# A change to a kernel

A Trainium2 kernel in Tile. Each change is traced through the code before it is run; then its result is given, and at the end why.

## The inputs

From the reference program:

~~~python
D_MODEL = 1024
BATCH = 1
SEQ = 512
DEPTH = 2
CHUNK = 64
QBLOCK = 128
N_A = DEPTH // 2
N_B = DEPTH - N_A
FOX_HEADS = 16
FOX_HEAD_DIM = 64
FOX_WIDTH = FOX_HEADS * FOX_HEAD_DIM
MLA_HEADS = 16
MLA_NOPE = 128
MLA_ROPE = 64
MLA_V = 128
KV_LORA = 256
Q_LORA = 768
ROPE_THETA = 10000.0
D_FF = 2816
CONV_W = 3
EPS = 1e-6
N_EVEN = (DEPTH + 1) // 2
N_ODD = DEPTH // 2
NSA_HEADS = 8
HEAD_DIM = 64
KV_GROUPS = 2
HEADS_PER_GROUP = NSA_HEADS // KV_GROUPS
N_BRANCH = 3
CMP_BLOCK = 32
CMP_STRIDE = 16
CMP_HIDDEN = 128
SEL_BLOCK = 64
SEL_TOPK = 8
WINDOW = 512
Q_BLOCK = 128
FORCE_BONUS = 1e4
NEG = -1e30
POOL_WIDTH = D_MODEL // 2
POOL_WINDOWS = (2, 4, 8, 16)
POOL_GROUPS = len(POOL_WINDOWS)
POOL_GROUP_DIM = POOL_WIDTH // POOL_GROUPS
NSA_WIDTH = NSA_HEADS * HEAD_DIM
KV_WIDTH = KV_GROUPS * HEAD_DIM
GATE_WIDTH = NSA_HEADS * N_BRANCH
IN_WIDTH = NSA_WIDTH + N_BRANCH * 2 * KV_WIDTH + GATE_WIDTH + POOL_WIDTH
MIX_WIDTH = NSA_WIDTH + POOL_WIDTH
CONV_WIDTH = 31
def setup_inputs(seed=0):
    out = dict(first_inputs(seed))
    for name, value in second_inputs(seed + 1).items():
        if name != "x":
            out[name + "_2"] = value
    return out
def setup_inputs(seed=0):
    import zlib
    import numpy as np
    out = dict(_drawn_inputs(seed))
    spreads = {}
    factors = {'fox_norm': 8.0,
     'kv_in_norm': 8.0,
     'kv_norm': 8.0,
     'mla_norm': 8.0,
     'q_norm': 8.0,
     'ffn_norm': 4.072,
     'ffn_conv_b': 8.0,
     'cmp_pos_k_2': 22.455,
     'conv_b_pw1_2': 5.916,
     'conv_b_dw_2': 3.107,
     'conv_ln_b_2': 6.224,
     'conv_b_pw2_2': 3.853}
    for name, (base, spread) in spreads.items():
        noise = np.random.default_rng([zlib.crc32(name.encode()), seed]).standard_normal(out[name].shape)
        drawn = base * np.exp(spread * noise) if base else spread * noise
        out[name] = __import__('jax').numpy.asarray(drawn.astype(out[name].dtype))
    for name, factor in factors.items():
        out[name] = (out[name] * factor).astype(out[name].dtype)
    return out
~~~

## The kernel

This version passes the check below. Parts that the changes do not touch are left out, as marked.

~~~python
from contextlib import ExitStack
import numpy as np
import concourse.bass as bass
import concourse.tile as tile
from concourse import mybir
from concourse._compat import with_exitstack
F32 = mybir.dt.float32
F32R = mybir.dt.float32r
AF = mybir.ActivationFunctionType
OP = mybir.AluOpType
AX = mybir.AxisListType
PSUM = bass.MemoryType.PSUM
P = 128
T = 512
D = 1024
NC8 = D // P
NQ = T // P
HT = T // 2
FF = 2816
HF = FF // P
RAW = 1024
NEGM = -1e30
EPS = 1e-6
_INS = [
# ... lines 25 to 31 left out
_VECS = {}
def _blocks(w, col_sets):
    k = w.shape[0] // P
    r = w.reshape(k, P, w.shape[1])
    return np.ascontiguousarray(
        np.stack([r[:, :, c].transpose(1, 0, 2).reshape(P, -1) for c in col_sets])
    )
def _cols(*starts, n=P):
    return np.concatenate([np.arange(s, s + n) for s in starts])
def _pad_rows(a, rows=P):
    out = np.zeros((rows, a.shape[1]), a.dtype)
    out[: a.shape[0]] = a
    return out
def _lay_out(i):
# ... lines 46 to 49 left out
    at = 0
    def add(name, a):
        nonlocal at
        _VECS[name] = (at, a.shape[1])
        at += a.shape[1]
        vec.append(_pad_rows(a))
    def fm(v):
        return v.reshape(-1, P).T
# ... lines 58 to 84 left out
    def per_tile(w):
        return _blocks(w, [_cols(m * P) for m in range(w.shape[1] // P)])
    def pairs(w, half):
        return _blocks(w, [_cols(j * P + s) for j in range(half // P) for s in (0, half)])
    w = g["w_fox_in"][0]
# ... lines 90 to 140 left out
    for j, n, _ in CONV_ON:
# ... lines 142 to 157 left out
    o["c_rope"] = np.ascontiguousarray(
        np.concatenate([np.tile(cs, (4, 1)), np.concatenate([-sn, sn, -sn, sn])], axis=1).astype(f)
# ... lines 160 to 167 left out
    o["c_inv"] = np.tile(
# ... lines 169 to 171 left out
PRIO_DMA = 300
PRIO_W = 100
CONV_V = .55
CONV_ON = [(0, 0, 0), (1, 0, 30), (2, 0, 0), (3, 0, 13), (4, 0, 0), (5, 31, 0), (6, 31, 0), (7, 31, 0)]
CHAINS = 4
STEP_G = 2400.0
NT_F = 2
NT_N = 2
X_AT = (0, 1, 2)
ON_N = (1, 3)
ON_NV = (0,)
CT = (1, 2)
R1 = 4000.0
R2 = 4000.0
EDGE_F = 2.5
EDGE_M = 2.5
EDGE_N = 3.0
UQ = "u0 u1 u2 y0 u3 y1 p0 y2 y3 p1"
LN_V = 2
LN_AT = (13, 19, 24)
PW_AT = (3, 6, 10)
class _Fill:
    def __init__(self, due=0.0):
        self.q = []
        self.due = 0.0
        self.left = due
        self.done = {"prep": 0, "scores": 0, "values": 0}
    def push(self, name, gen, at=None, gate=None):
        self.q.insert(len(self.q) if at is None else at, (name, gen, gate))
    def run(self, ns):
        self.due += ns
        while self.due > 0:
# ... lines 204 to 211 left out
            except StopIteration:
                self.q.remove(task)
    def share(self, part):
        self.run(max(self.left, 0.0) * part)
    def _all(self, gen):
        for step in gen:
            self.left -= step
    def need(self, name):
        for task in [t for t in self.q if t[0] == name]:
            self._all(task[1])
            self.q.remove(task)
    def drain(self):
        while self.q:
            self._all(self.q.pop(0)[1])
@with_exitstack
def _body(ctx, tc, a, out):
    nc = tc.nc
    V, S, G, PE = nc.vector, nc.scalar, nc.gpsimd, nc.tensor
    cp = ctx.enter_context(tc.tile_pool(name="cp", bufs=1))
    wp = ctx.enter_context(tc.tile_pool(name="wp", bufs=3))
    xp = ctx.enter_context(tc.tile_pool(name="xp", bufs=1))
    tp = ctx.enter_context(tc.tile_pool(name="tp", bufs=1))
    ps = ctx.enter_context(tc.tile_pool(name="ps", bufs=8, space=PSUM))
    def phase(name):
        return tc.tile_pool(name=name, bufs=1, reuse_waits="tile")
    def bank(name="acc"):
        return ps.tile([P, T], F32, tag="ps", name=name)
    def narrow(pool, n, dt=F32, line=128, **kw):
        return pool.tile([P, -(-n // line) * line], dt, **kw)[:, :n]
    nvec = a["vecs"].shape[1]
    vecs = narrow(cp, nvec, line=32, name="vecs")
    x = xp.tile([P, NC8, T], F32, name="x")
    xs = [xp.tile([P, NC8, T], F32R, name="xs" + s) for s in "hl"]
    gg = narrow(cp, NC8, line=32, name="gg")
    mhalf = narrow(cp, NQ, line=32, name="mhalf")
    ident = cp.tile([P, P], F32, name="ident")
    nc.sync.dma_start(vecs[:, :NC8], a["vecs"][:, :NC8])
    def load_x():
        for c in range(NC8):
            nc.sync.dma_start(x[:, c], a["xt"][:, c * T : (c + 1) * T])
            if c in X_AT:
                yield
        nc.sync.dma_start(ident, a["c_ident"])
        nc.sync.dma_start(vecs[:, NC8:], a["vecs"][:, NC8:])
        yield
    ones = cp.tile([P, P], F32, name="ones")
    G.memset(ones, 1.0)
    G.memset(mhalf, -0.5)
    def vec(name, j, rows=P):
        o = _VECS[name][0] + j
        return vecs[:rows, o : o + 1]
    def bc(t):
        return t.bitcast(F32)
    def split(hi, lo, src, scale=None):
        if scale is None:
            return S.copy(hi, src), V.tensor_sub(lo, src, bc(hi))
        return (S.activation(hi, src, AF.Copy, scale=scale),
                V.scalar_tensor_tensor(lo, src, scale, bc(hi), op0=OP.mult, op1=OP.subtract))
    def load(src, k, ahead=PRIO_DMA, own=None):
        n = src.shape[-1]
        with tc.high_priority(offset=ahead):
            raw = wp.tile([P, RAW], F32, tag="raw", name="raw", bufs=3)
            nc.sync.dma_start(raw[:, :n], src)
        with tc.high_priority(offset=min(ahead, PRIO_W)):
            pool, name, kw = (own[0], own[1], {"bufs": own[2]}) if own else (wp, "", {})
            hi = pool.tile([P, RAW], F32R, tag=name + "hi", name=name + "hi", **kw)
            lo = pool.tile([P, RAW], F32R, tag=name + "lo", name=name + "lo", **kw)
            split(hi[:, :n], lo[:, :n], raw[:, :n])
        return [z[:, :n].rearrange("p (k c) -> p k c", k=k) for z in (hi, lo)]
    last_mm = [None]
    def mm3(acc, lh, ll, rh, rl, first, last):
        PE.matmul(acc, lh, rh, start=first, stop=False)
        PE.matmul(acc, lh, rl, start=False, stop=False)
        last_mm[0] = PE.matmul(acc, ll, rh, start=False, stop=last).ins
    def mm2(acc, w, rh, rl, first, last):
        PE.matmul(acc, w, rh, start=first, stop=False)
        PE.matmul(acc, w, rl, start=False, stop=last)
    def join(hi, lo, po):
        S.copy(hi, po[:64])
        V.tensor_sub(lo, po[:64], bc(hi))
        V.tensor_add(lo, bc(lo), po[64:])
    STEP = 3 * 216.0
    def lin(acc, w, act, ks, cols, first=True, last=True, w0=0):
        wh, wl = w
        ah, al = act
        for n, k in enumerate(ks):
            mm3(acc, wh[:, k - w0, cols], wl[:, k - w0, cols], ah[:, k], al[:, k],
                first and n == 0, last and n == len(ks) - 1)
            yield STEP
    def go(gen):
        for _ in gen:
            pass
    def sl(m, n=P):
        return slice(m * n, (m + 1) * n)
    class Stats:
        def __init__(self):
            self.s = None
            self.n = 0
        def add(self, src, on=None, scale=1.0, sum_on=None):
            self.n += 1
            if self.s is None:
                sq = tp.tile([P, T], F32, name="ssum", tag="ssum", bufs=2)
            else:
                sq = tp.tile([P, T], F32, name="sq", tag="sq", bufs=3)
# ... lines 316 to 323 left out
        def sums(self):
            pt = bank("pst")
            for i in range(NQ):
                PE.matmul(pt[:, i : i + 1], self.s[:, sl(i)], ones[:, 0:1], start=True, stop=True)
            return pt[:, :NQ]
    def rsqrt(dst, src, n, eps, cols=NQ):
        v = narrow(tp, NQ, line=16, name="var", tag="var", bufs=2)[:, :cols]
        V.tensor_scalar(v, src, 1.0 / n, eps, op0=OP.mult, op1=OP.add)
        G.tensor_tensor(dst, v, mhalf[:, :cols], op=OP.pow)
    last_t = [None]
    def wide(r, tiles=range(NQ)):
        pr = bank("pr")
        for i in tiles:
            last_t[0] = PE.transpose(pr[:, sl(i)], r[:, i : i + 1].to_broadcast([P, P]), ident).ins
        return pr
    def spread(r, pool, name):
        rb = pool.tile([P, T], F32, name=name, tag=name)
        S.copy(rb, wide(r))
        return rb
    class Norm:
        def __init__(self, st, n, pool, name, tiles=1):
            self.st, self.n, self.pool, self.name = st, n, pool, name
            self.left = tiles
            self.put_off = []
            self.t = self.b = None
        def step(self):
            if self.t is None:
                line = 16 if self.pool is rp else 64
                self.t = narrow(self.pool, NQ, line=line, name=self.name + "t", tag=self.name + "t", bufs=2)
                self.square(self.t)
            elif self.b is None:
                self.b = spread(self.t, self.pool, self.name)
                for f in self.put_off:
                    f()
                self.put_off = []
        def square(self, t):
            rsqrt(t, self.st.sums(), self.n, EPS)
        def tick(self):
            self.left -= 1
            if self.left <= 0:
                self.step()
        def after(self, f):
            if self.b is None:
                self.put_off.append(f)
            else:
                f()
        def force(self):
            self.step()
            self.step()
    def hl(pool, n, name, bufs=1):
        return [pool.tile([P, n, T], F32R, name=name + s, tag=name + s, bufs=bufs) for s in "hl"]
    rp = ctx.enter_context(tc.tile_pool(name="rp", bufs=1))
    def split_x(gname, dst=None, st=None, square_on=None):
        dst = dst or xs
        for c in range(NC8):
            last = split(dst[0][:, c], dst[1][:, c], x[:, c], vec(gname, c))
            if st is not None:
                st.add(x[:, c], square_on)
        return last
    def norm_in(gname, square_on=None, tiles=1):
        st = Stats()
        split_x(gname, None, st, square_on)
        return Norm(st, D, rp, "r", tiles)
    def add_x(c, acc):
        V.tensor_add(x[:, c], x[:, c], acc)
    def out_proj(name, act, nk, per, blocks, b0=0, k0=0, late=False):
# ... lines 390 to 406 left out
    own = [slice(0, 64), slice(64, P)]
    def stack_q(f, s, name, pool):
        t = pool.tile([P, T], F32R, name=name, tag=name)
        S.copy(t[own[s]], f[own[s]])
        V.tensor_sub(t[own[1 - s]], f[own[s]], bc(t[own[s]]))
        return t
    def stack_k(f, s, ka, kl):
        S.copy(ka[own[s]], f[own[s]])
        V.tensor_copy(ka[own[1 - s]], f[own[s]])
        V.tensor_sub(kl[own[s]], f[own[s]], bc(ka[own[s]]))
    class Head:
        def __init__(self, pool, score, mask, scale, value, done, rows_scale=None, po=None, on_s=(), on_v=()):
            self.__dict__.update(locals())
        def scores(self):
# ... lines 421 to 424 left out
            for i in range(NQ):
# ... lines 426 to 428 left out
                lg = pool.tile([P, n], F32, name=f"lg{i}", tag=f"lg{i}", bufs=2)
# ... lines 430 to 441 left out
        def transposes(self):
            self.pt = []
            for j in range(NQ):
                n = T - P * j
                pt = bank("pt")
                for i in range(j, NQ):
                    PE.transpose(pt[:, sl(i - j)], self.p[i][:, sl(j)], ident)
                ph = self.pool.tile([P, n], F32R, name=f"ph{j}", tag=f"ph{j}")
                pl = self.pool.tile([P, n], F32R, name=f"pl{j}", tag=f"pl{j}")
                split(ph, pl, pt[:, :n])
                self.pt.append((ph, pl))
        def values(self):
            po = self.po or [bank("po"), True]
            for j in range(NQ):
                v = self.value(j)
                first, last = po[1] and j == 0, self.done is not None and j == NQ - 1
                if len(v) == 2:
                    mm3(po[0][:, P * j :], *v, *self.pt[j], first, last)
                else:
                    mm2(po[0][:, P * j :], *v, *self.pt[j], first, last)
            po[1] = False
            if self.done is not None:
                self.done(po[0])
# ... lines 465 to 485 left out
    def fox():
        with ExitStack() as es:
            pool = es.enter_context(phase("f_x"))
            cm = pool.tile([P, T], F32, name="cm")
            qb = [pool.tile([P, T], F32R, name=f"qb{s}") for s in range(2)]
            kb = [pool.tile([P, T], F32R, name=f"kb{s}") for s in range(2)]
# ... lines 492 to 497 left out
            cum = pool.tile([16, 2, T], F32R, name="cum")
# ... lines 499 to 512 left out
            def forget():
                z = pool.tile([16, T], F32, name="z", tag="qf", bufs=4)
                z2 = pool.tile([16, T], F32, name="z2", tag="qf", bufs=4)
                V.tensor_mul(z, accs[0][:16], norm.b[:16])
                V.tensor_scalar(z, z, vec("b_f", 0, 16), -1.0, op0=OP.add, op1=OP.mult)
                S.activation(z2, z, AF.Abs)
                S.activation(z2, z2, AF.Exp, scale=-1.0)
                S.activation(z2, z2, AF.Ln, bias=1.0)
                V.scalar_tensor_tensor(z, z, 0.0, z2, op0=OP.max, op1=OP.add)
                V.tensor_tensor_scan(out=z2, data0=z, data1=z, initial=0.0, op0=OP.add, op1=OP.bypass)
                V.tensor_copy(cum[:, 0], z2)
                V.tensor_sub(cum[:, 1], z2, bc(cum[:, 0]))
            def qk_out(p, m, acc):
                f = pool.tile([P, T], F32, name="qf", tag="qf", bufs=4)
                if m == 0:
                    fs[p] = [f]
                    V.scalar_tensor_tensor(f, acc, 0.125, norm.b, op0=OP.mult, op1=OP.mult)
                else:
                    fs[p].append(f)
                    V.tensor_mul(f, acc, norm.b)
# ... lines 533 to 535 left out
            def v_task(c):
                v = vs[c] = pool.tile([P, NQ, 4, 2, 64], F32R, name="v", tag="v", bufs=2)
# ... lines 538 to 550 left out
            def qk_task(p):
                for m in range(2):
                    w = load(a["fox_qk"][2 * p + m], NC8)
                    acc = bank("pq")
                    yield from lin(acc, w, xs, range(NC8), sl(0))
                    qk_out(p, m, acc)
# ... lines 557 to 565 left out
            def prep(h):
# ... lines 567 to 572 left out
                ka = pool.tile([P, T], F32R, name=f"ka{s}", tag=f"ka{s}")
# ... lines 574 to 576 left out
                def score(acc, i, n):
                    PE.matmul(acc, qa[:, sl(i)], ka[:, :n], start=True, stop=False)
                    PE.matmul(acc, qb[s][:, sl(i)], kb[s][:, :n], start=False, stop=True)
                def value(j):
                    fill.need(("v", p // 2))
                    return [vs[p // 2][:, j, h % 4].rearrange("p z d -> p (z d)")]
                def done(po):
                    join(o[0][rw, p], o[1][rw, p], po)
# ... lines 585 to 588 left out
    def ffn(wi, wo, gname, convw, l):
        with phase(wi) as pool:
# ... lines 591 to 593 left out
            def evict(t, acc):
                j, m = divmod(t, 2)
                y = ys[m] = pool.tile([P, T], F32, name=f"y{m}", tag=f"y{m}", bufs=2)
                if convw:
                    u = pool.tile([P, T], F32, name="u", tag="u", bufs=2)
                    V.tensor_mul(u, acc, norm.b)
                    jj = j + HF * m
                    S.activation(y, u, AF.Identity, scale=vec(f"cw{l}2", jj), bias=vec(f"cb{l}", jj))
                    for sh in (1, 2):
                        V.scalar_tensor_tensor(y[:, sh:], u[:, : T - sh], vec(f"cw{l}{2 - sh}", jj), y[:, sh:],
                                               op0=OP.mult, op1=OP.add)
                else:
                    V.tensor_mul(y, acc, norm.b)
                if m == 1:
                    g, v = ys[0], ys[1]
                    S.activation(g, g, AF.Silu)
                    V.tensor_mul(g, g, v)
                    split(hs[0][:, j], hs[1][:, j], g)
# ... lines 612 to 623 left out
    def conv_ffn(l):
        ffn(f"ffn_in{l}", f"ffn_out{l}", f"ffn_norm{l}", True, l)
    def swiglu(l):
        ffn(f"swi_in{l}", f"swi_out{l}", f"ffn2_{l}", False, l)
    def mla():
        with ExitStack() as es:
# ... lines 630 to 632 left out
            kra = kp.tile([P, T], F32R, name="kra")
            krl = [kp.tile([P, T], F32R, name=f"krl{s}") for s in range(2)]
            for s in range(2):
                G.memset(bc(krl[s]), 0.0)
            cm = kp.tile([P, T], F32, name="cm")
            nc.sync.dma_start(cm, a["c_chunk"])
            cr = kp.tile([P, T], F32, name="cr")
            sr = kp.tile([P, T], F32, name="sr")
            def tables(rb):
                for n, t in enumerate((cr, sr)):
                    nc.sync.dma_start(t, a["c_rope"][:, sl(n, T)])
                    V.tensor_mul(t, t, rb)
            def rotate(acc, rows=P):
                sw = tp.tile([P, T], F32, name="sw", tag="sq", bufs=3)
                for b in range(0, rows, 64):
                    S.copy(sw[b : b + 32], acc[b + 32 : b + 64])
                    S.copy(sw[b + 32 : b + 64], acc[b : b + 32])
                t1 = tp.tile([P, T], F32, name="t1", tag="sq", bufs=3)
                V.tensor_mul(t1[:rows], acc[:rows], cr[:rows])
                V.tensor_mul(sw[:rows], sw[:rows], sr[:rows])
                V.tensor_add(t1[:rows], t1[:rows], sw[:rows])
                return t1
            with phase("m_x") as pool:
# ... lines 656 to 662 left out
                def low(acc, m, st, dst, gname):
                    f = pool.tile([P, T], F32, name="ckv", tag="qf", bufs=2)
                    V.tensor_mul(f, acc, norm.b)
                    st.add(f)
                    split(dst[0][:, m], dst[1][:, m], f, vec(gname, m))
                def rope_k(acc):
                    tables(norm.b)
                    f = rotate(acc, 64)
                    stack_k(f, 0, kra, krl[0])
                    V.tensor_copy(krl[1][64:], bc(krl[0][:64]))
# ... lines 673 to 695 left out
            def v_task(c):
                wh, wl = load(a["uv"][c], 2)
                v = vs[c] = [pool.tile([P, NQ, 256], F32R, name="v" + s, tag="v" + s, bufs=2) for s in "hl"]
                for i in range(NQ):
                    acc = bank("pv")
                    for k in range(2):
                        mm3(acc[:, :256], lat[0][:, k, sl(i)], lat[1][:, k, sl(i)], wh[:, k], wl[:, k],
                            k == 0, k == 1)
                        yield STEP / 2
                    split(v[0][:, i], v[1][:, i], acc[:, :256], nl.t[:, i : i + 1])
            def r_task(p):
                w = load(a["uqr"][p], 6)
                acc = bank("pq")
                yield from lin(acc, w, qlat, range(6), sl(0))
                def out():
                    fr[p] = rotate(acc)
                nq.after(out)
                nl.tick()
            def h_task(h):
                w = load(a["uqk"][h], 8)
                res = qk[h] = {}
                def out(nm, acc, r):
                    f = pool.tile([P, T], F32, name="qf", tag="qf", bufs=2)
                    V.tensor_mul(f, acc, r.b)
                    for z in "hl":
                        res[nm + z] = pool.tile([P, T], F32R, name=nm + z, tag=nm + z, bufs=2)
                    split(res[nm + "h"], res[nm + "l"], f)
# ... lines 723 to 741 left out
                def score(acc, i, n):
                    qh, ql, kh, kl = [qk[h][z] for z in ("qh", "ql", "kh", "kl")]
                    mm3(acc, qh[:, sl(i)], ql[:, sl(i)], kh[:, :n], kl[:, :n], True, False)
                    PE.matmul(acc, qr[:, sl(i)], kra[:, :n], start=False, stop=False)
                    PE.matmul(acc, qr[:, sl(i)], krl[s][:, :n], start=False, stop=True)
                def value(j):
                    fill.need(("v", p))
                    return [z[:, j, sl(s)] for z in vs[p]]
# ... lines 750 to 765 left out
    def nsa():
        with ExitStack() as es:
# ... lines 768 to 770 left out
            ka = {(b, g): kp.tile([P, T], F32R, name=f"ka{b}{g}") for b in range(2) for g in range(2)}
            kl = {(b, g): kp.tile([P, T], F32R, name=f"kl{b}{g}") for b in range(2) for g in range(2)}
# ... lines 773 to 775 left out
            vs = kp.tile([P, NQ, 4, 2, 64], F32R, name="v")
            gates = kp.tile([P, NQ, 24], F32, name="gates")
# ... lines 778 to 782 left out
            kcs = [kp.tile([P, 64], F32R, name="kc" + s) for s in "hl"]
            G.memset(bc(kcs[1]), 0.0)
            vcs = kp.tile([P, 4, 2, 2, 64], F32R, name="vc")
            G.memset(bc(vcs), 0.0)
            pcs = [kp.tile([P, 2, T], F32R, name="pc" + s) for s in "hl"]
# ... lines 788 to 796 left out
            def square(t):
                rsqrt(r1, st1.sums(), D, EPS)
                m2 = narrow(tp, NQ, line=16, name="m2", tag="m2")
                V.tensor_mul(m2, st2.sums(), r1)
                V.tensor_mul(m2, m2, r1)
                rsqrt(t, m2, D, EPS)
                V.tensor_mul(t, t, r1)
            norm.square = square
            def residual():
                rb1 = spread(r1, pool, "r1b")
                for c in range(NC8):
                    V.scalar_tensor_tensor(x[:, c], x[:, c], vec("final", c), rb1, op0=OP.mult, op1=OP.mult)
            with phase("n_x") as pool:
                w2 = pool.tile([P, P], F32, name="w2")
                nc.sync.dma_start(w2, a["cw2"][0])
                w2h = pool.tile([P, 2, P], F32R, name="w2h")
                w2l = pool.tile([P, 2, P], F32R, name="w2l")
                for d in range(2):
                    split(w2h[:, :, own[d]], w2l[:, :, own[d]], w2.rearrange("p (s d) -> p s d", s=2))
                def c_proj(m):
# ... lines 817 to 819 left out
                    def out():
                        bl = pool.tile([P, 16, 2, 32], F32, name="bl")
# ... lines 822 to 833 left out
                        bh[m] = pool.tile([P, 16, 64], F32R, name="bh", tag="bh", bufs=2)
                        bo[m] = pool.tile([P, 16, 64], F32R, name="bo", tag="bo", bufs=2)
# ... lines 836 to 839 left out
                def c_mlp(m):
                    ph = bank("ph")
                    for half in range(2):
                        w1 = load(a["cw1"][m * 2 + half], 8)
                        for c in range(8):
                            cc = half * 8 + c
                            mm3(ph[:64, :P], bh[m][:, cc], bo[m][:, cc], w1[0][:, c], w1[1][:, c], cc == 0, cc == 15)
                            yield STEP / 2
                    hds[m] = pool.tile([64, P], F32, name="hd")
                    S.activation(hds[m], ph[:64, :P], AF.Gelu_apprx_tanh)
                hds = {}
                def c_t(m):
# ... lines 852 to 855 left out
                    if m == 0:
                        hh = pool.tile([P, 64], F32R, name="hh")
                        ho = pool.tile([P, 64], F32R, name="ho")
                        split(hh, ho, hd)
                        hds[m] = hh, ho
                    else:
                        hh = pool.tile([P, 2, 4, 32], F32R, name="hh4")
                        ho = pool.tile([P, 2, 4, 32], F32R, name="ho4")
# ... lines 864 to 886 left out
                def q_proj(m):
                    w = load(a["nsa_q"][m], NC8)
                    acc = bank("pq")
                    yield from lin(acc, w, xs, range(NC8), sl(0))
                    f = pool.tile([P, T], F32, name="qf", tag="qf", bufs=2)
                    V.scalar_tensor_tensor(f, acc, 0.125, norm.b, op0=OP.mult, op1=OP.mult)
                    for g in range(2):
                        qs[g, m] = stack_q(f, g, f"q{g}{m}", kp)
# ... lines 895 to 909 left out
                def k_proj(m):
                    w = load(a["nsa_k"][m], NC8)
                    acc = bank("pk")
                    yield from lin(acc, w, xs, range(NC8), sl(0))
                    f = pool.tile([P, T], F32, name="qf", tag="qf", bufs=2)
                    V.tensor_mul(f, acc, norm.b)
                    for g in range(2):
                        stack_k(f, g, ka[m, g], kl[m, g])
# ... lines 918 to 923 left out
            def u_task(gi):
# ... lines 925 to 927 left out
                u = tp.tile([P, T], F32, name="u", tag="sq", bufs=3)
                V.tensor_mul(u, acc, norm.b)
                cur = u
                for st in range(gi + 1):
                    sh = 1 << st
                    nx = tp.tile([P, T], F32, name="nx", tag="sq", bufs=3)
# ... lines 934 to 941 left out
                dh = pool.tile([P, T], F32R, name="dh")
                dl = pool.tile([P, T], F32R, name="dl")
# ... lines 944 to 946 left out
            def y_task(gi):
                pw = load(a["pool_w"][gi], 1)
                acc = bank("py")
                mm3(acc, pw[0][:, 0], pw[1][:, 0], *uu[gi], True, True)
                split(po2[0][:, gi % 2], po2[1][:, gi % 2], acc, vec("pool_scale", gi))
                yield STEP
            clg, csm = {}, {}
            def cmp_scores(g):
# ... lines 955 to 960 left out
                lg = clg[g] = pool.tile([P, NQ * 4, 32], F32, name=f"lg{g + 2}", tag=f"lg{3}", bufs=2)
# ... lines 962 to 976 left out
            def cmp_t(g):
                pt = bank("pt")
                for i in range(NQ):
                    PE.transpose(pt[:, sl(i)], clg[g][:, 4 * i : 4 * i + 4].rearrange("p r n -> p (r n)"), ident)
                split(pcs[0][:, g], pcs[1][:, g], pt)
# ... lines 982 to 988 left out
            def prep(t):
# ... lines 990 to 993 left out
                if b == 0:
                    bias = state["bias", h] = pool.tile([P, T], F32, name="abias", tag="abias", bufs=2)
                    nc.sync.dma_start(bias, a["c_alibi"][h])
                def score(acc, i, n):
                    PE.matmul(acc, qs[g, r][:, sl(i)], ka[b, g][:, :n], start=True, stop=False)
                    PE.matmul(acc, qs[g, r][:, sl(i)], kl[b, g][:, :n], start=False, stop=True)
                def value(j):
                    if b == 0 and j == 0:
                        mm2(state[h][0], vcs[:, r, g].rearrange("p z d -> p (z d)"), pcs[0][:, g], pcs[1][:, g], True, False)
                    return [vs[:, j, 2 * b + g].rearrange("p z d -> p (z d)")]
                def done(po):
                    join(o[0][own[g], r], o[1][own[g], r], po)
                hd = Head(pool, score, state["bias", h], 1.0, value, done if b else None, gates[:, :, h * 3 + 1 + b],
                          on_s=ON_N, on_v=ON_NV)
                base = hd.values
                def values():
                    if b == 0:
                        state[h] = [bank("po"), False]
                    hd.po = state[h]
                    base()
# ... lines 1014 to 1022 left out
    def conformer():
        with ExitStack() as es:
            zp = es.enter_context(phase("c_z"))
            zc = zp.tile([P, NC8, T], F32, name="zc")
            cmean = zp.tile([P, T], F32, name="cmean")
            d1 = zp.tile([P, T], F32, name="d1")
            db = zp.tile([P, T], F32, name="lnd")
            small = narrow(zp, 6 * NQ, name="lnt")
            G.memset(small, 0.0)
            st = Stats()
            norm = norm_in("mix2_1")
            norms = []
            order = [c[0] for c in CONV_ON]
            plan = {c[0]: c[1:] for c in CONV_ON}
            with phase("c_x") as pool:
                def conv(j, z, n_pe, n_dma):
                    y = zc[:, j]
                    if n_pe:
                        zh = narrow(pool, T + 30, F32R, name="zh", tag="zh", bufs=2)
                        zl = narrow(pool, T + 30, F32R, name="zl", tag="zl", bufs=2)
                        for t in (zh, zl):
                            G.memset(bc(t[:, :30]), 0.0)
                        split(zh[:, 30:], zl[:, 30:], z)
                        bg["p"].push(j, by_pe(j, y, zh, zl))
                        return
                    S.activation(y, z, AF.Identity, scale=vec("w_dw", j * 31 + 30), bias=vec("b_dw", j))
                    sums[j] = [y] if n_dma == 30 else []
                    if n_dma:
                        bg["g"].push(j, by_dma(j, z, n_dma))
                    if n_dma < 30:
                        bg["v"].push(j, by_vector(j, y, z, n_dma))
                ready, sums = [], {}
                shifted, centred = [], set()
                def centre(j):
                    if st.s is None:
                        V.tensor_copy(d1, zc[:, j])
                    else:
                        V.tensor_add(d1, d1, zc[:, j])
                    st.add(zc[:, j], None, 1.0, V)
                def convolved(j):
                    ready.append(j)
                    if shifted:
                        if j not in centred:
                            shift(j)
                        centre(j)
                def provisional():
                    shifted.append(True)
                    s1 = tp.tile([P, T], F32, name="s1", tag="sq", bufs=3)
                    V.tensor_add(s1, zc[:, ready[0]], zc[:, ready[1]])
                    V.tensor_add(s1, s1, zc[:, ready[2]])
                    pm = bank("pm")
                    PE.matmul(pm, ones, s1, start=True, stop=True)
                    S.activation(cmean, pm, AF.Copy, scale=1.0 / (3 * P))
                    for j in ready:
                        shift(j)
                        centre(j)
                def shift(j):
                    V.tensor_sub(zc[:, j], zc[:, j], cmean)
                def by_vector(j, y, z, k0):
                    for k in range(k0, 30):
                        sh = 30 - k
                        V.scalar_tensor_tensor(y[:, sh:], z[:, : T - sh], vec("w_dw", j * 31 + k), y[:, sh:],
                                               op0=OP.mult, op1=OP.add)
                        yield 660.0
                    if k0:
                        bg["v"].push(j, add_sums(j, y))
                    else:
                        convolved(j)
                def add_sums(j, y):
                    bg["g"].need(j)
                    for part in sums[j]:
                        V.tensor_add(y, y, part)
                        yield 660.0
                    convolved(j)
                def product(dst, src, scale):
                    i = S.activation(dst, src, AF.Copy, scale=scale).ins
                    tc.add_manual_dep(i, last_mm[0].name, mybir.DependencyInfo(
                        mybir.DependencyClass.Sync, mybir.DependencyReason.DATA), reason="pace")
                def by_dma(j, z, n_dma):
                    parts = sums[j]
                    for n, k in enumerate(reversed(range(n_dma))):
                        sh = 30 - k
                        if len(parts) < CHAINS:
                            part = pool.tile([P, T], F32, name="part", tag="part", bufs=2 * CHAINS - 1)
                            G.memset(part[:, :sh], 0.0)
                            product(part[:, sh:], z[:, : T - sh], vec("w_dw", j * 31 + k))
                            parts.append(part)
                        else:
                            pr = pool.tile([P, T], F32, name="pr", tag="pr", bufs=6)
                            product(pr[:, sh:], z[:, : T - sh], vec("w_dw", j * 31 + k))
                            G.dma_start(parts[n % CHAINS][:, sh:], pr[:, sh:], accum_op=OP.add)
                        yield STEP_G
                    while len(parts) > 1:
                        half = len(parts) // 2
                        if n_dma < 30 and half == 1:
                            break
                        for to, of in zip(parts[:half], parts[half:]):
                            G.dma_start(to, of, accum_op=OP.add)
                        del parts[half:]
                        yield STEP_G
                    if n_dma == 30:
                        convolved(j)
                first = {}
                for c, n, _ in CONV_ON:
                    first[c] = sum(-(-m // 8) for d, m, _ in CONV_ON if d < c)
                def by_pe(j, y, zh, zl):
                    if j == order[-1]:
                        yield from halves(j, y, zh, zl)
                        return
                    acc = bank("pcv")
                    for k in range(31):
                        if k % 8 == 0:
                            n = min(8, 31 - k)
                            wh, wl = load(a["dwd"][first[j] + k // 8][:, : n * P], n)
                        mm3(acc, wh[:, k % 8], wl[:, k % 8], zh[:, k : k + T], zl[:, k : k + T], k == 0, k == 30)
                        yield STEP
                    if not shifted:
                        S.activation(y, acc, AF.Identity, bias=vec("b_dw", j))
                    else:
                        V.scalar_tensor_tensor(y, acc, vec("b_dw", j), cmean, op0=OP.add, op1=OP.subtract)
                        centred.add(j)
                    convolved(j)
                def halves(j, y, zh, zl):
                    ws = []
                    for h in range(2):
                        hs = sl(h, HT)
                        acc = bank("pcv")[:, :HT]
                        for k in range(31):
                            if k % 8 == 0 and h == 0:
                                n = min(8, 31 - k)
                                ws.append(load(a["dwd"][first[j] + k // 8][:, : n * P], n, own=(pool, "d", 4)))
                            wh, wl = ws[k // 8]
                            zk = slice(k + h * HT, k + h * HT + HT)
                            with ExitStack() as behind:
                                if h and k in LN_AT:
                                    behind.enter_context(tc.issue_after(next(norms[0])))
                                mm3(acc, wh[:, k % 8], wl[:, k % 8], zh[:, zk], zl[:, zk], k == 0, k == 30)
                            yield STEP / 2
                        if h == 0:
                            bg["v"].drain()
                            bg["g"].drain()
                        V.scalar_tensor_tensor(y[:, hs], acc, vec("b_dw", j), cmean[:, hs], op0=OP.add, op1=OP.subtract)
                        sq = tp.tile([P, T], F32, name="sq", tag="sq", bufs=3)
                        S.activation(sq[:, :HT], y[:, hs], AF.Square)
                        V.tensor_add(d1[:, hs], d1[:, hs], y[:, hs])
                        V.tensor_add(st.s[:, hs], st.s[:, hs], sq[:, :HT])
                        norms.append(layer_norm(h))
                def layer_norm(h):
                    hs, tiles = sl(h, HT), range(h * NQ // 2, (h + 1) * NQ // 2)
                    rt, dt, d2 = (small[:, (3 * h + z) * NQ : (3 * h + z + 1) * NQ] for z in range(3))
                    pd, pq = bank("pd"), bank("pst")
                    for p, of in ((pd, d1), (pq, st.s)):
                        for i in tiles:
                            last = PE.matmul(p[:, i : i + 1], of[:, sl(i)], ones[:, 0:1], start=True, stop=True)
                    ts = slice(tiles[0], tiles[-1] + 1)
                    rt, dt, d2 = rt[:, ts], dt[:, ts], d2[:, ts]
                    V.tensor_scalar(dt, pd[:, ts], 1.0 / D, None, op0=OP.mult)
                    V.tensor_mul(d2, dt, dt)
                    yield last.ins
                    pdb = wide(small[:, (3 * h + 1) * NQ :], tiles)
                    S.copy(db[:, hs], pdb[:, hs])
                    V.scalar_tensor_tensor(d2, pq[:, ts], 1.0 / D, d2, op0=OP.mult, op1=OP.subtract)
                    rsqrt(rt, d2, 1.0, 1e-5, NQ // 2)
                    yield last_t[0]
                    rb = wide(small[:, 3 * h * NQ :], tiles)
                    for c in range(NC8):
                        if c < LN_V:
                            V.tensor_sub(zc[:, c, hs], zc[:, c, hs], pdb[:, hs])
                        else:
                            G.tensor_sub(zc[:, c, hs], zc[:, c, hs], db[:, hs])
                    for c in range(NC8):
                        V.tensor_mul(zc[:, c, hs], zc[:, c, hs], rb[:, hs])
                        S.activation(zc[:, c, hs], zc[:, c, hs], AF.Silu, scale=vec("ln_g", c), bias=vec("ln_b", c))
                        split(xs[0][:, c, hs], xs[1][:, c, hs], zc[:, c, hs])
                    yield last_t[0]
                bg = {"v": _Fill(), "g": _Fill(), "p": _Fill()}
                def beside(gen):
                    for ns in gen:
                        bg["v"].run(ns * CONV_V)
                        bg["g"].run(ns)
                def evict(j, acc, acg):
                    sg = pool.tile([P, T], F32, name="sg", tag="sg", bufs=2)
                    V.tensor_mul(sg, acg, norm.b)
                    S.activation(sg, sg, AF.Sigmoid, bias=vec("b_pw1", 8 + j))
                    z = pool.tile([P, T], F32, name="z", tag="z", bufs=6)
                    V.tensor_mul(z, acc, norm.b)
                    V.scalar_tensor_tensor(z, z, vec("b_pw1", j), sg, op0=OP.add, op1=OP.mult)
                    conv(j, z, *plan[j])
                for j in order:
                    accs = []
                    for m in range(2):
                        w = load(a["pw1"][2 * j + m], NC8)
                        accs.append(bank())
                        beside(lin(accs[m], w, xs, range(NC8), sl(0)))
                        norm.tick()
                    norm.after(lambda j=j, accs=accs: evict(j, *accs))
                while bg["p"].q:
                    task = bg["p"].q[0]
                    if len(bg["p"].q) == 1:
                        provisional()
                    beside(task[1])
                    if task in bg["p"].q:
                        bg["p"].q.remove(task)
            pool = es.enter_context(phase("c_y"))
            ws = [load(a["pw2"][m], NC8, own=None if m < 3 else (pool, "w", 3)) for m in range(6)]
            for h, ms in ((0, (0, 1, 2)), (0, (3, 4, 5)), (1, (0, 1, 2)), (1, (3, 4, 5)), (None, (6, 7))):
                hs = slice(0, T) if h is None else sl(h, HT)
                w2 = [load(a["pw2"][m], NC8) for m in ms] if h is None else [ws[m] for m in ms]
                accs = [bank()[:, hs] for m in ms]
                for k in range(NC8):
                    for acc, w in zip(accs, w2):
                        mm3(acc, w[0][:, k], w[1][:, k], xs[0][:, k, hs], xs[1][:, k, hs], k == 0, k == NC8 - 1)
                    if h == 0 and (ms[0] // 3) * NC8 + k in PW_AT:
                        next(norms[1])
                for m, acc in zip(ms, accs):
                    V.scalar_tensor_tensor(x[:, m, hs], acc, vec("b_pw2", m), x[:, m, hs], op0=OP.add, op1=OP.add)
    def final(gname):
        st = Stats()
        for c in range(NC8 - 1):
            st.add(x[:, c])
        sq = tp.tile([P, T], F32, name="sq", tag="sq", bufs=3)
        S.activation(sq, x[:, NC8 - 1], AF.Square)
        for c in range(NC8):
            S.activation(x[:, c], x[:, c], AF.Copy, scale=vec(gname, c))
        pt = bank("pst")
        for i in range(NQ):
            PE.matmul(pt[:, i : i + 1], st.s[:, sl(i)], ones[:, 0:1], start=True, stop=False)
            PE.matmul(pt[:, i : i + 1], sq[:, sl(i)], ones[:, 0:1], start=False, stop=True)
        rt = narrow(rp, NQ, line=16, name="rt", tag="rt", bufs=2)
        rsqrt(rt, pt[:, :NQ], D, EPS)
        pr = wide(rt)
        rb = rp.tile([P, T], F32, name="r", tag="r")
# ... lines 1255 to 1271 left out
def kernel(**inputs):
# ... lines 1273 to 1276 left out
    aps = {
        n[3:]: nc.dram_tensor(n, v.shape, mybir.dt.from_np(v.dtype), kind="ExternalInput").ap()
        for n, v in arrays.items()
    }
    out = nc.dram_tensor("out_t", (P, NC8 * T), F32, kind="ExternalOutput").ap()
# ... lines 1282 to 1287 left out
~~~

## The check

Each version is built for the chip and then run in the instruction-level simulator with its race detector on. The run must end, and the outputs must be finite and agree with the reference within bounds. A version can fail by a data race, a semaphore race, a deadlock, NaN or inf, wrong values, a read of memory that it has not written, or a refusal by the build. The simulator fills memory that was never written with NaN and refuses most reads of bytes that still belong to an earlier tile. Tile gives a tile its slot at its first write; tiles of one tag take their slots in the order in which the code first writes them, while other ready work may be reordered; a deadlock over slots is found when the kernel is built.

## Change 1, to the kernel above

~~~diff
--- before.py
+++ after.py
@@ -267,7 +267,7 @@
             return S.copy(hi, src), V.tensor_sub(lo, src, bc(hi))
         return (S.activation(hi, src, AF.Copy, scale=scale),
                 V.scalar_tensor_tensor(lo, src, scale, bc(hi), op0=OP.mult, op1=OP.subtract))
-    def load(src, k, ahead=PRIO_DMA, own=None):
+    def load(src, k, ahead=PRIO_DMA, own=None, diag=None):
         n = src.shape[-1]
         with tc.high_priority(offset=ahead):
             raw = wp.tile([P, RAW], F32, tag="raw", name="raw", bufs=3)
@@ -276,7 +276,12 @@
             pool, name, kw = (own[0], own[1], {"bufs": own[2]}) if own else (wp, "", {})
             hi = pool.tile([P, RAW], F32R, tag=name + "hi", name=name + "hi", **kw)
             lo = pool.tile([P, RAW], F32R, tag=name + "lo", name=name + "lo", **kw)
-            split(hi[:, :n], lo[:, :n], raw[:, :n])
+            if diag is None:
+                split(hi[:, :n], lo[:, :n], raw[:, :n])
+            else:
+                S.copy(hi[:, :n], raw[:, :n])
+                for i in range(k):
+                    S.activation(lo[:, i * P : (i + 1) * P], ident, AF.Copy, scale=diag[:, i : i + 1])
         return [z[:, :n].rearrange("p (k c) -> p k c", k=k) for z in (hi, lo)]
     last_mm = [None]
     def mm3(acc, lh, ll, rh, rl, first, last):
@@ -1027,11 +1032,18 @@
             cmean = zp.tile([P, T], F32, name="cmean")
             d1 = zp.tile([P, T], F32, name="d1")
             db = zp.tile([P, T], F32, name="lnd")
-            small = narrow(zp, 6 * NQ, name="lnt")
+            small = narrow(zp, 32 + 93, name="lnt")
             G.memset(small, 0.0)
             st = Stats()
             norm = norm_in("mix2_1")
             norms = []
+            n_diag = 31 * sum(n == 31 for _, n, _ in CONV_ON)
+            c0 = min(c for c, n, _ in CONV_ON if n)
+            wdw = vecs[:, _VECS["w_dw"][0] + 31 * c0 :][:, :n_diag]
+            wdl = small[:, 32 : 32 + n_diag]
+            wdh = tp.tile([P, T], F32, name="sq", tag="sq", bufs=3)[:, :n_diag]
+            S.copy(wdh.bitcast(F32R), wdw)
+            V.tensor_sub(wdl, wdw, wdh)
             order = [c[0] for c in CONV_ON]
             plan = {c[0]: c[1:] for c in CONV_ON}
             with phase("c_x") as pool:
@@ -1069,10 +1081,9 @@
                     shifted.append(True)
                     s1 = tp.tile([P, T], F32, name="s1", tag="sq", bufs=3)
                     V.tensor_add(s1, zc[:, ready[0]], zc[:, ready[1]])
-                    V.tensor_add(s1, s1, zc[:, ready[2]])
                     pm = bank("pm")
                     PE.matmul(pm, ones, s1, start=True, stop=True)
-                    S.activation(cmean, pm, AF.Copy, scale=1.0 / (3 * P))
+                    S.activation(cmean, pm, AF.Copy, scale=1.0 / (2 * P))
                     for j in ready:
                         shift(j)
                         centre(j)
@@ -1091,7 +1102,8 @@
                 def add_sums(j, y):
                     bg["g"].need(j)
                     for part in sums[j]:
-                        V.tensor_add(y, y, part)
+                        if part is not y:
+                            V.tensor_add(y, y, part)
                         yield 660.0
                     convolved(j)
                 def product(dst, src, scale):
@@ -1112,19 +1124,13 @@
                             product(pr[:, sh:], z[:, : T - sh], vec("w_dw", j * 31 + k))
                             G.dma_start(parts[n % CHAINS][:, sh:], pr[:, sh:], accum_op=OP.add)
                         yield STEP_G
-                    while len(parts) > 1:
-                        half = len(parts) // 2
-                        if n_dma < 30 and half == 1:
-                            break
-                        for to, of in zip(parts[:half], parts[half:]):
-                            G.dma_start(to, of, accum_op=OP.add)
-                        del parts[half:]
-                        yield STEP_G
                     if n_dma == 30:
-                        convolved(j)
+                        bg["v"].push(j, add_sums(j, parts[0]), at=0)
                 first = {}
                 for c, n, _ in CONV_ON:
                     first[c] = sum(-(-m // 8) for d, m, _ in CONV_ON if d < c)
+                def low(j, k):
+                    return wdl[:, 31 * (j - c0) + k :]
                 def by_pe(j, y, zh, zl):
                     if j == order[-1]:
                         yield from halves(j, y, zh, zl)
@@ -1133,7 +1139,7 @@
                     for k in range(31):
                         if k % 8 == 0:
                             n = min(8, 31 - k)
-                            wh, wl = load(a["dwd"][first[j] + k // 8][:, : n * P], n)
+                            wh, wl = load(a["dwd"][first[j] + k // 8][:, : n * P], n, diag=low(j, k))
                         mm3(acc, wh[:, k % 8], wl[:, k % 8], zh[:, k : k + T], zl[:, k : k + T], k == 0, k == 30)
                         yield STEP
                     if not shifted:
@@ -1150,7 +1156,7 @@
                         for k in range(31):
                             if k % 8 == 0 and h == 0:
                                 n = min(8, 31 - k)
-                                ws.append(load(a["dwd"][first[j] + k // 8][:, : n * P], n, own=(pool, "d", 4)))
+                                ws.append(load(a["dwd"][first[j] + k // 8][:, : n * P], n, own=(pool, "d", 4), diag=low(j, k)))
                             wh, wl = ws[k // 8]
                             zk = slice(k + h * HT, k + h * HT + HT)
                             with ExitStack() as behind:
@@ -1218,7 +1224,7 @@
                     norm.after(lambda j=j, accs=accs: evict(j, *accs))
                 while bg["p"].q:
                     task = bg["p"].q[0]
-                    if len(bg["p"].q) == 1:
+                    if len(bg["p"].q) == 2:
                         provisional()
                     beside(task[1])
                     if task in bg["p"].q:
~~~

### Trace

1. Hunks in order.
   - `load` gains `diag`. With it, `hi` is a copy of `raw`, and `lo` is filled 128 columns at a time from `ident` with a per-partition scale.
   - `small` goes from 24 to 125 columns. New views are `wdw`, `wdl` and `wdh` (tag "sq"), with one ScalarE copy and one VectorE subtraction.
   - `provisional` uses two blocks and scale 1/(2P).
   - `add_sums` skips `part is y`.
   - `by_dma` loses its merge loop, and the 30-tap case pushes `add_sums` at position 0 of `bg["v"]`.
   - `low(j, k)` is added, and both `dwd` loads pass `diag`.
   - `provisional` fires at queue length 2 instead of 1.

2. Space for `small`. `narrow(zp, 125)` rounds 125 up to 128 columns. Formerly 24 was rounded up to 128 as well, so growth is zero. `wdl = small[:, 32:125]` has 93 columns. `layer_norm` uses columns up to (3*1+2+1)*4 = 24, which is below 32, so the regions are disjoint.

3. Who writes `wdl` before it is read? `G.memset(small, 0.0)` comes first, then `V.tensor_sub(wdl, wdw, wdh)`. The overlap is a write after write inside one tile, and Tile orders it. `wdw` starts at `_VECS["w_dw"][0] + 155` and spans 93 columns, up to 248 = 8*31. `vec("w_dw", j * 31 + 30)` with j = 7 reaches index 247, so the range lies inside the vector. `vecs` is filled by the DMA in `load_x`, which the passing code already relies on for this same vector.

4. Operands of the new pair. `S.copy(wdh.bitcast(F32R), wdw)` writes 93 rounded words, and the subtraction reads those 93 words as F32. All operands are SBUF, four bytes wide, starting at partition 0, so no VectorE input pair starts in different quadrants. `wdh` takes one of three "sq" slots after the tiles of `norm_in` and releases it after the subtraction. Nothing it waits for comes after it in the code.

5. `lo` for j = 5, k = 0: `low` gives `wdl[:, 0:]`, n = 8, and eight activations fill columns 0 to 1023. For j = 6, k = 16 the start is 31 + 16 = 47, and i = 7 reads 54. For j = 7, k = 24 the start is 62 + 24 = 86, n = 7, and the last read is column 92, the final one of 93. The seven activations write 896 columns, and the rearranged view covers `[:, :n]` = 896. No unwritten column is read.

6. Is the value right? `ident` times w_low[p] gives a diagonal matrix, with zeros elsewhere. `hi` is the F32R copy of the diagonal matrix, and `wdh` is the F32R copy of the tap, both by ScalarE. Tap k pairs with `zh[:, k : k + T]` after a 30-column pad. That is a shift of 30 - k, as in `by_vector`'s `w_dw` index `j * 31 + k`. The lines that build `dwd` are left out. The vector path and the matmul path must use one tap order, and the printed indices agree with that. The scale is a [P,1] fp32 SBUF operand, which ScalarE takes per partition according to the Trainium skill's page on ScalarE. `small` and `ident` both stay alive through the phase.

7. The part lists. For j = 1, `sums[1] = [y]`. Steps n = 0, 1, 2 (k = 29, 28, 27) create three parts. Step n = 3 goes to `parts[3]`, n = 4 to `parts[0]`, which is y, and n = 29 to `parts[1]`. `add_sums(j, parts[0])` passes the same object, so `part is not y` skips y and adds three parts. The sum is complete, and y is not doubled. For j = 3 the list starts empty, four parts are made, and y there is `zc[:, 3]`, not in the list, so all four are added. Tag "part" needs 3 + 4 = 7 slots and has `2 * CHAINS - 1` = 7, so no later part waits for a release.

8. Are accumulating DMAs ordered with the additions? The DMA page of the Trainium skill warns that an accumulate loses a write that lands between its read and write unless the completion semaphore is awaited. Each `G.dma_start(parts[n % CHAINS][:, sh:], ...)` and the `V.tensor_add(y, y, part)` name the same tile bytes. Tile therefore emits a wait from the DMA to the addition, and from one accumulate to the next. The removed merge DMAs carried no explicit wait of their own.

9. Could `add_sums(1)` be pushed too late? In `halves`, `bg["v"].drain()` precedes `bg["g"].drain()`, so a `by_dma(1)` ending inside the second would strand it. A `lin` is 8*648 = 5184 ns. Task 1 enters at j = 1, and projections 2 to 7 give 12*5184 = 62208. Task 5 on the PE adds 31*648 = 20088, total 82296. `by_dma(1)` costs 30*2400 = 72000, so it ends during channel 5's convolution. Part of `run` is left out, but its printed loop runs while `due > 0`. The push therefore happens well before the drains. Channel 3 does not push, because `n_dma == 30` is false.

10. Does inserting at 0 break a running task? The push occurs inside `bg["g"].run`, while `bg["v"].run` is not on the stack, since `beside` calls them one after the other. The nested call `bg["g"].need(3)` from the vector queue runs only tasks named 3. `add_sums(1)` later calls `need(1)`, by which time `StopIteration` has removed that task, so no generator re-enters itself.

11. `provisional` at length 2. The `while` loop begins with [5, 6, 7]. Length 3 runs task 5, length 2 calls `provisional` and runs 6, and length 1 runs 7. It is called exactly once. Is `ready` at least two long? Channel 5 calls `convolved(5)` itself. Vector time from j = 1 to 7 is 14*5184*0.55 = 39917 ns, and channel 0 needs 30*660 = 19800, so channel 0 is in as well. Channel 2 ends near 39600. Both indices exist.

12. Does each channel get shifted and counted once? Those in `ready` at the call are shifted and centred there. Channel 6 now takes the branch `V.scalar_tensor_tensor(y, acc, vec("b_dw", j), cmean, ...)`, adds itself to `centred`, and `convolved(6)` only centres it. Any channel finishing later (3 and 4 for instance) goes through `shift` and `centre` after its last sum. Channel 7 subtracts `cmean` in `halves`, whose drains come before the `d1` and `st.s` additions. All eight are counted once. The new branch has one PSUM input and an SBUF output, which VectorE may do.

13. Does a two-block mean change the result? `ones` times `s1` sums 128 rows of two blocks, and 1/(2P) is their mean. `layer_norm` subtracts the remaining mean `dt` and uses E[z²] − dt², so a common offset cancels. Cancellation is mild when the residual is no larger than the spread. Factors such as 3.107 on `conv_b_dw_2` put spread across channels, not a shared offset that two blocks would miss.

14. Slots and pacing. `product` depends on `last_mm[0]`, an earlier matmul. The new activations depend on `ident`, `small` and the lo slot. The last channel makes four loads against `own=(pool, "d", 4)`, all in half 0. No cycle appears. `raw` is released after one copy.

15. Weighing. No fault was reached. The riskiest new access is the late-pushed `add_sums(1)` reading parts filled by accumulating DMAs. It closes on `bg["v"].push(j, add_sums(j, parts[0]), at=0)`, reached at 72000 of 82296 ns, together with Tile's waits on those tiles. The remainder of the risk lies in the left-out `dwd` layout and `run`. The forecast is that the version should pass.

Verdict before the run: it passes the check (chance of passing: 88 in 100).

### Result

The version passed the check. It also gave the right result on a Trainium2 chip.

## Why change 1 passed

A near version was refused by the build:

~~~text
ValueError: Not enough space for pool "c_x" with 84 kb per partition, max_allocated=0 in MemoryType.SB. There was 83.46875 kb per partition left
  Pool allocated at kernel.py:1049
  line 1290, in kernel: _body(tc, aps, out)
~~~

From that version to this one:

~~~diff
--- before.py
+++ after.py
@@ -1033,5 +1033,5 @@
             d1 = zp.tile([P, T], F32, name="d1")
             db = zp.tile([P, T], F32, name="lnd")
-            small = narrow(zp, 6 * NQ, name="lnt")
+            small = narrow(zp, 32 + 93, name="lnt")
             G.memset(small, 0.0)
             st = Stats()
@@ -1041,8 +1041,8 @@
             c0 = min(c for c, n, _ in CONV_ON if n)
             wdw = vecs[:, _VECS["w_dw"][0] + 31 * c0 :][:, :n_diag]
-            wdh = narrow(zp, n_diag, F32R, name="wdh")
-            wdl = narrow(zp, n_diag, name="wdl")
-            S.copy(wdh, wdw)
-            V.tensor_sub(wdl, wdw, bc(wdh))
+            wdl = small[:, 32 : 32 + n_diag]
+            wdh = tp.tile([P, T], F32, name="sq", tag="sq", bufs=3)[:, :n_diag]
+            S.copy(wdh.bitcast(F32R), wdw)
+            V.tensor_sub(wdl, wdw, wdh)
             order = [c[0] for c in CONV_ON]
             plan = {c[0]: c[1:] for c in CONV_ON}
@@ -1082,8 +1082,7 @@
                     s1 = tp.tile([P, T], F32, name="s1", tag="sq", bufs=3)
                     V.tensor_add(s1, zc[:, ready[0]], zc[:, ready[1]])
-                    V.tensor_add(s1, s1, zc[:, ready[2]])
                     pm = bank("pm")
                     PE.matmul(pm, ones, s1, start=True, stop=True)
-                    S.activation(cmean, pm, AF.Copy, scale=1.0 / (3 * P))
+                    S.activation(cmean, pm, AF.Copy, scale=1.0 / (2 * P))
                     for j in ready:
                         shift(j)
@@ -1127,5 +1126,5 @@
                         yield STEP_G
                     if n_dma == 30:
-                        bg["v"].push(j, add_sums(j, zc[:, j]), at=0)
+                        bg["v"].push(j, add_sums(j, parts[0]), at=0)
                 first = {}
                 for c, n, _ in CONV_ON:
@@ -1226,5 +1225,5 @@
                 while bg["p"].q:
                     task = bg["p"].q[0]
-                    if len(bg["p"].q) == 1:
+                    if len(bg["p"].q) == 2:
                         provisional()
                     beside(task[1])
~~~

The easiest place to break was SBUF space. The near version allocated `wdh = narrow(zp, n_diag, F32R, name="wdh")` and `wdl = narrow(zp, n_diag, name="wdl")`. With `n_diag` = 93 and the default `line=128`, each takes 128 columns, 512 bytes per partition, so 1 KiB together. The message says pool "c_x" wanted 84 kb and 83.46875 kb was left, a shortage of 0.53125 kb (544 bytes).

The passing version drops both tiles. `small = narrow(zp, 32 + 93, name="lnt")` rounds 125 columns to 128, exactly what `6 * NQ` = 24 columns was already rounded to, so the 93 low parts lie in padding that was paid for. `wdh` borrows a slot of tag "sq" in `tp`, whose shape `[P, T]` and `bufs=3` are unchanged. If nothing else moved, 84.46875 kb is left, 0.46875 kb spare; that remainder is computed, not printed.

The sharing is sound because `layer_norm` slices `small` only up to column 24, `wide` on the open slice reads at most column 19, and `wdl` starts at 32. The last low tap read is column 92 of 93. `wdh` is needed only until `V.tensor_sub(wdl, wdw, wdh)`, so a rotating slot is enough. The rounding rule comes from the code, and the limit comes from the message.

The trace in hindsight. The forecast was right. Step 2 decided it: 24 and 125 columns both round up to 128, so `zp` does not grow, and the two users of `small` stay apart. It did not total "c_x", so it could not show how thin the margin was. Step 6 rested on the left-out `dwd` layout, and step 9 on the partly left-out `run`; its 82296 and 72000 recount correctly. Step 13 guessed that two blocks give a good enough provisional mean. The result settles these as far as the check's bounds and the one reported chip result go, for these inputs only.

To carry over. When a change adds small per-partition tables beside a nearly full pool, round each to its allocation line first, and check whether they fit in the padding of a tile that lives long enough, clear of that tile's other columns.
